# A change to a kernel

A Trainium2 kernel in raw Bass. Each change is traced through the code before it is run; then its result is given, and at the end why.

## The inputs

From the reference program:

~~~python
D_MODEL = 1024
BATCH = 1
SEQ = 1024
DEPTH = 1
CHUNK = 64
Q_BLOCK = 128
HEAD_DIM = 64
DA_HEADS = 4
DA_VDIM = 2 * HEAD_DIM
DA_QK_WIDTH = DA_HEADS * 2 * HEAD_DIM
DA_WIDTH = DA_HEADS * DA_VDIM
SB_HEADS = 8
SB_WIDTH = SB_HEADS * HEAD_DIM
MIX_WIDTH = DA_WIDTH + SB_WIDTH
IN_WIDTH = 2 * DA_QK_WIDTH + DA_WIDTH + 3 * SB_WIDTH
ROPE_THETA = 500000.0
ROPE_DIM = HEAD_DIM // 4
PEER_HEADS = 8
PEER_QDIM = 256
PEER_HALF = PEER_QDIM // 2
N_KEYS = 128
N_EXPERTS = N_KEYS * N_KEYS
PEER_TOPK = 16
PEER_TOKEN_BLOCK = 128
EPS = 1e-6
kernel_name = "hybrid_diffattn_stickbreaking_peer"
_drawn_inputs = setup_inputs
def setup_inputs(seed: int = 0) -> dict:
    key = jax.random.key(seed)
    ks = jax.random.split(key, 12)
    f32 = jnp.float32
    nrm = lambda k, shp, sc: jax.random.normal(k, shp, f32) * sc
    return {
        "x": nrm(ks[0], (BATCH, SEQ, D_MODEL), 1.0),
        "norm1_g": 1.0 + nrm(ks[1], (DEPTH, D_MODEL), 0.02),
        "w_in": nrm(ks[2], (DEPTH, D_MODEL, IN_WIDTH), D_MODEL ** -0.5),
        "da_qk_norm_g": 1.0 + nrm(ks[3], (DEPTH, 2, HEAD_DIM), 0.02),
        "da_lambda": nrm(ks[4], (DEPTH, 4, HEAD_DIM), 0.1),
        "da_subln_g": 1.0 + nrm(ks[5], (DEPTH, DA_VDIM), 0.02),
        "w_out": nrm(ks[6], (DEPTH, MIX_WIDTH, D_MODEL), MIX_WIDTH ** -0.5),
        "norm2_g": 1.0 + nrm(ks[7], (DEPTH, D_MODEL), 0.02),
        "peer_wq": nrm(ks[8], (DEPTH, D_MODEL, PEER_HEADS * PEER_QDIM), D_MODEL ** -0.5),
        "peer_keys": nrm(ks[9], (DEPTH, PEER_HEADS, 2, N_KEYS, PEER_HALF), PEER_HALF ** -0.5),
        "peer_u": nrm(ks[10], (DEPTH, N_EXPERTS, D_MODEL), D_MODEL ** -0.5),
        "peer_v": nrm(ks[11], (DEPTH, N_EXPERTS, D_MODEL), PEER_HEADS ** -0.5),
    }
def setup_inputs(seed=0):
    import zlib
    import numpy as np
    out = dict(_drawn_inputs(seed))
    spreads = {}
    factors = {'da_lambda': 126.824, 'da_subln_g': 2.898, 'norm2_g': 4.259}
    for name, (base, spread) in spreads.items():
        noise = np.random.default_rng([zlib.crc32(name.encode()), seed]).standard_normal(out[name].shape)
        drawn = base * np.exp(spread * noise) if base else spread * noise
        out[name] = __import__('jax').numpy.asarray(drawn.astype(out[name].dtype))
    for name, factor in factors.items():
        out[name] = (out[name] * factor).astype(out[name].dtype)
    return out
~~~

## The kernel

This version passes the check below. Parts that the changes do not touch are left out, as marked.

~~~python
import concourse.bass as bass
from concourse import mybir
from contextlib import ExitStack
F = mybir.dt.float32
R = mybir.dt.float32r
U32 = mybir.dt.uint32
ACT = mybir.ActivationFunctionType
ALU = mybir.AluOpType
AX = mybir.AxisListType
P = 128
T = 1024
D = 1024
C = D // P
TB = T // P
HALF = 512
PEER_HEADS = 8
K = 16
NK = 128
PICKS = PEER_HEADS * K
GB = 2
# ... lines 21 to 23 left out
def project(nc, a_hi, a_lo, ident, iota, neg_half, ident_d, iota_d, cos_d, sin_d, x_d, norm_g_d, w_d, qk_g_d,
            q_hi_d, q_lo_d, k_hi_d, k_lo_d, v_d, mask_raw, mask, unit, lam, sub_g, mask_da_d, mask_sb_d, lam_d, sub_g_d, first_pair, pair_in):
    G = 6
    ITEMS = 8
    HD = 64
    NH = HALF // HD
    ROT = HD // 4 // 2
    with ExitStack() as c:
        def sb(name, shape, dt=F):
            return c.enter_context(nc.sbuf_tensor(name, shape, dt))
        def sem(name):
            return c.enter_context(nc.semaphore(name))
# ... lines 36 to 97 left out
        def _(sp):
# ... lines 99 to 112 left out
            def store(n):
# ... lines 114 to 116 left out
                if what[0] == "v":
                    cols = slice(0, HALF) if what == "va" else slice(HALF, D)
                    sp.dma_start(v_d[k * P:(k + 1) * P, cols], st[:, m % 2]).then_inc(v_out[m % 2], 16)
                    return
                cols = slice((k % 2) * HALF, (k % 2) * HALF + HALF)
                pair = k // 2 + (4 if what[1] == "b" else 0)
                hi_d, lo_d = (q_hi_d, q_lo_d) if what[0] == "q" else (k_hi_d, k_lo_d)
                sp.dma_start(hi_d[pair][:, cols], st_hi[:, m % 2].bitcast(F)).then_inc(qk_out[m % 2], 16)
                sp.wait_ge(st_lo_ok, m + 1)
                sp.dma_start(lo_d[pair][:, cols], st_lo[:, m % 2].bitcast(F)).then_inc(qk_out[m % 2], 16)
# ... lines 127 to 332 left out
                    dve.tensor_tensor(t[0], q1, co, ALU.mult)
                    dve.tensor_tensor(t[1], q2, si, ALU.mult)
                    dve.tensor_tensor(t[2], q2, co, ALU.mult)
                    dve.tensor_tensor(t[3], q1, si, ALU.mult).then_inc(rot_mul, 1)
                    dve.wait_ge(rot_mul, m + 1)
                    dve.tensor_tensor(q1, t[0], t[1], ALU.subtract)
                    dve.tensor_tensor(q2, t[2], t[3], ALU.add).then_inc(rot_ok, 1)
            store_lows(0, 2 * ITEMS)
            dve.tensor_copy(unit[:, :], ident[:, :])
            dve.tensor_copy(mask[:, :, :], mask_raw[:, :, :])
            store_lows(2 * ITEMS, len(stores))
        @block.tensor
        def _(pe):
            def turn_x(tb):
                pe.wait_ge(xs_ok, tb + 1)
                if tb >= 2:
                    pe.wait_ge(lo_ok, tb - 1)
                for ch in range(C):
                    last = pe.transpose(tr_ps[:, tb % 2, ch], x[:, tb % 4, ch * P:(ch + 1) * P], ident[:, :])
                last.then_inc(tr_ok, 1)
            def item(g, k):
                n = ITEMS * g + k
                if 4 <= n < 4 + 2 * ITEMS:
                    pe.wait_ge(copied, n - 3)
                if n >= 4 + 2 * ITEMS:
                    pe.wait_ge(st_ok, stores_until(n - 4))
                    if (n - 4) // ITEMS in (3, 4):
                        pe.wait_ge(st_lo_ok, lows_until("qb" if (n - 4) // ITEMS == 3 else "kb", (n - 4) % ITEMS))
                s = g % 2
                if g in (3, 4):
                    wide = slice((k % 2) * HALF, (k % 2) * HALF + HALF)
                    cols = slice(k // 2 * P, k // 2 * P + P)
                    passes = [(w[:, s, ch, cols], a[:, ch, wide]) for ch in range(C)
                              for w, a in ((w_hi, a_hi), (w_hi, a_lo), (w_lo, a_hi))]
                else:
                    rows = slice(k * P, (k + 1) * P)
                    passes = [(a[:, ch, rows], w[:, s, ch]) for ch in range(C)
                              for a, w in ((a_hi, w_hi), (a_lo, w_hi), (a_hi, w_lo))]
                for m, (l, r) in enumerate(passes):
                    if n == 0 and m % 6 == 0:
                        pe.wait_ge(w_first_lo if m < 12 else w_lo_ok, m // 6 % 2 + 1)
                    last = pe.matmul(pr_ps[:, n % 4], l, r, start=m == 0, stop=m == len(passes) - 1)
                last.then_inc(pr_ok, 1)
            def turn_heads(which, pair):
                pe.wait_ge(rot_ok, 2 * which + 2)
                if pair >= 2:
                    pe.wait_ge(st_lo_ok, lows_until("ka" if which else "qa", 2 * (pair - 2) + 1))
                elif which:
                    pe.wait_ge(st_lo_ok, lows_until("qa", 2 * (pair + 2) + 1))
                for tb in range(TB):
                    last = pe.transpose(tr_ps[:, pair % 2, tb],
                                        qk[:, which, tb, pair * P:(pair + 1) * P], ident[:, :])
                last.then_inc(qt_ok, 1)
            pe.wait_ge(small_in, 32)
            for tb in range(TB):
                turn_x(tb)
                if tb >= 1:
                    pe.wait_ge(lo_ok, tb)
                    item(0, tb - 1)
            for g in range(G):
                if g:
                    pe.wait_ge(w_lo_ok, 4 * g + 2)
                for k in range(ITEMS - 1 if g == 0 else 0, ITEMS):
                    if g == 0:
                        pe.wait_ge(lo_ok, k + 1)
                    item(g, k)
                    if g in (2, 3) and k % 2:
                        turn_heads(g - 2, k // 2)
EXPERT_SIGNALS = (
    "u_in", "u_hi_ok", "u_lo_ok", "q_ok", "top_ok3", "sc_out", "hid_ok", "gate_mm", "gate_ok", "dotted0",
    "late_dotted0", "last_out0", "hid_out0", "pick_ok", "v_in", "a_in0", "g_in", "gated", "v_hi_ok", "v_lo_ok",
    "v_lo_first", "act_hi_ok", "act_lo_ok", "act_lo_first", "x_in3", "small_in3",
    "first_lo_pool", "w_in3", "w_hi_ok3", "w_lo_ok3", "pr_ok3",
    "h_added", "h_out", "ss_ok3", "var_ok3", "rstd_ok3", "xs_ok3", "tr_ok3", "hi_ok3", "lo_ok3", "sc_ok",
    "eight_ok", "rest_ok3", "sc_sb", "score_in", "hid_mm", "hot_ok", "col_ok", "table_ok", "stage_out0",
    "ranked", "looked", "exped", "turned", "tables", "kept", "found_in0", "late_in0", "h_in", "part_ok",
    "acc_added", "seeded", "found4_in0", "found4_in1", "found4_in2", "found4_in3", "picked0", "first_copied",
    "out_ok", "acc_in0", "dotted1", "late_dotted1", "last_out1", "hid_out1", "a_in1", "first_lo_dve",
    "stage_out1", "found_in1", "found_odd_in0", "found_odd_in1", "late_in1", "picked1", "acc_in1",
)
class Shared:
    def __init__(self, nc, c, sem):
        self.banks = c.enter_context(nc.psum_tensor("banks", [P, 8, HALF], F))
        COLS, J, DENSE = 2, 4, TB - GB
        with ExitStack() as routing:
            def sb(name, shape, dt=F):
                return routing.enter_context(nc.sbuf_tensor(name, shape, dt))
            self.gain = sb("gain3", [P, D])
            self.w_raw = sb("w_raw3", [P, C, HALF])
            self.xs = sb("xs", [P, 2, D])
            self.keysT = sb("keysT", [P, 2 * PEER_HEADS, NK])
            self.w_hi = sb("w_hi3", [P, 2, C, HALF], R)
            self.w_lo = sb("w_lo3", [P, 2, C, HALF], R)
            self.h = sb("h", [P, TB, D])
            self.key_top = self.h[:, 0].rearrange("p (b n k) -> p b n k", b=4, k=K)
            self.key_ix = self.h[:, 1].bitcast(U32).rearrange("p (b n k) -> p b n k", b=4, k=K)
        with ExitStack() as experts:
            def sb(name, shape, dt=F):
                return experts.enter_context(nc.sbuf_tensor(name, shape, dt))
            self.u_raw = sb("u_raw", [P, C, P])
            self.u_hi, self.u_lo = [], []
            for n in range(2):
                self.u_hi.append(sb(f"u_hi{n}", [P, C, P], R))
                self.u_lo.append(sb(f"u_lo{n}", [P, C, P], R))
            self.row_hot = sb("row_hot", [P, 2, 8, NK])
            self.found_odd = sb("found_odd", [P, GB, D])
            self.hid = sb("hid", [P, 2, TD])
            self.row_t = sb("row_t", [P, P])
            self.col_t = sb("col_t", [P, P])
            self.g_t = sb("g_t", [P, P])
            sb("rest_of_row", [P, P])
            self.score = sb("score", [P, 2 * PEER_HEADS, NK])
            self.found = sb("found", [P, GB, D])
            self.stage = sb("stage", [P, 2, NK, 64])
            self.top = sb("top", [P, PEER_HEADS, 2, K])
            self.top_ix = sb("top_ix", [P, PEER_HEADS, 2, K], U32)
            self.top_ixf = sb("top_ixf", [P, PEER_HEADS, 2, K])
            self.pick_part = sb("pick_part", [P, 2, PEER_HEADS, K], U32)
            self.expert = sb("expert", [P, 2, PEER_HEADS, K])
            self.best = sb("best", [P, PEER_HEADS, K])
            self.pick = sb("pick", [P, PEER_HEADS, K], U32)
            self.share = sb("share", [P, PEER_HEADS, K])
            self.pick_u = sb("pick_u", [P, GB, PICKS], U32)
            self.pick_share = sb("pick_share", [P, GB, PICKS])
        with ExitStack() as last:
            def sb(name, shape, dt=F):
                return last.enter_context(nc.sbuf_tensor(name, shape, dt))
            a_hi01 = sb("act_hi01", [P, COLS, TD], R)
            a_lo01 = sb("act_lo01", [P, COLS, TD], R)
            self.acc = sb("acc", [P, DENSE, D])
            found3 = sb("found4_3", [P, GB, D])
            found1 = sb("found4_1", [P, GB, D])
            found0 = sb("found4_0", [P, GB, D])
            self.v_raw = sb("v_raw", [P, COLS, D])
            with ExitStack() as low:
                a_lo00 = low.enter_context(nc.sbuf_tensor("act_lo00", [P, COLS, TD], R))
            self.act_first = sb("act_first", [P, COLS, TD])
            act1 = sb("act_in1", [P, COLS, TD])
            self.gate_in = sb("gate_in", [P, TD // 64, J, 64])
            act0 = sb("act_in0", [P, COLS, TD])
            a_hi1 = sb("act_hi1", [P, J, TD], R)
            a_lo1 = sb("act_lo1", [P, J, TD], R)
            sb("rest_of_stage", [P, 512])
            a_hi00 = sb("act_hi00", [P, COLS, TD], R)
        c.enter_context(nc.sbuf_tensor("room", [P, 33920], F))
        def small(name, shape):
            return c.enter_context(nc.sbuf_tensor(name, shape, F))
        self.tick3 = small("tick3", [P, 4])
        self.ss = small("ss3", [P, TB])
        self.rstd = small("rstd3", [P, TB])
        self.total = small("total", [P, 2, PEER_HEADS])
        self.tick = small("tick", [P, 1])
        self.lag = (6, 11)
        self.late = (7, 12)
        self.act_in = (act0, act1)
        self.a_hi = ((a_hi00[:, :, :], a_hi01[:, :, :]), (a_hi1[:, 0:COLS], a_hi1[:, COLS:J]))
        self.a_lo = ((a_lo00[:, :, :], a_lo01[:, :, :]), (a_lo1[:, 0:COLS], a_lo1[:, COLS:J]))
# ... lines 490 to 499 left out
        self.dotted = [sem("dotted0"), sem("dotted1")]
        self.late_dotted = [sem("late_dotted0"), sem("late_dotted1")]
        self.last_out = [sem("last_out0"), sem("last_out1")]
        self.hid_out = [sem("hid_out0"), sem("hid_out1")]
        self.pick_ok = sem("pick_ok")
        self.v_in = sem("v_in")
        self.a_in = [sem("a_in0"), sem("a_in1")]
# ... lines 507 to 509 left out
        self.v_lo_ok = sem("v_lo_ok")
        self.v_lo_first = sem("v_lo_first")
# ... lines 512 to 514 left out
def route(nc, block, sem, m, a_hi, a_lo, x_first, ident, x_d, w_out_d, norm_g_d, wq_d, keysT_d, h_d, uT_d, score_d):
# ... lines 516 to 520 left out
    rest = xs[:, 1, 0:HALF].rearrange("p (b n) -> p b n", b=4)
# ... lines 522 to 530 left out
    first_lo = [sem("first_lo_pool"), sem("first_lo_dve")]
# ... lines 532 to 554 left out
    def _(sp):
# ... lines 556 to 570 left out
        for tb in range(TB):
            sp.wait_ge(added, TB + tb + 1)
            sp.dma_start(h_d[tb * P:(tb + 1) * P, :], h[:, tb]).then_inc(h_out, 16)
# ... lines 574 to 654 left out
    def _(dve):
# ... lines 656 to 694 left out
        def first_eight(key):
# ... lines 696 to 700 left out
            for b in range(4):
                last = dve.match_replace(rest[:, b], top[:, b, key, 0:8], sc_ps[:, 0, b], LOW)
# ... lines 703 to 705 left out
        def second_eight(key):
            reached(rest_ok, key + 1, 2)
            for b in range(4):
                last = dve.max(top[:, b, key, 8:16], rest[:, b])
            last.then_inc(eight_ok, 1)
            reached(eight_ok, 2 * key + 2, 3)
            for b in range(4):
                last = dve.max_index(top_ix[:, b, key, 8:16], top[:, b, key, 8:16], rest[:, b])
# ... lines 714 to 725 left out
    def _(pe):
        def out_item(g, tb):
# ... lines 728 to 730 left out
            rows = slice(tb * P, (tb + 1) * P)
            passes = [(a[:, ch, rows], w[:, g % 2, ch]) for ch in range(C)
# ... lines 733 to 746 left out
        def query_item(n):
# ... lines 748 to 751 left out
            cols = slice(k // 2 * P, k // 2 * P + P)
            passes = [(w[:, g % 2, ch, cols], a[:, ch, wide]) for ch in range(C)
# ... lines 754 to 786 left out
def hidden(nc, block, sem, m, x_hi, x_lo, x_first, iota, iota16, ident, side_hot, uT_d, u_d, v_d, score_d, hid_d, gate_d,
# ... lines 788 to 793 left out
    PARTS = 4
# ... lines 795 to 803 left out
    LATE = m.late
    COLS = 2
# ... lines 806 to 809 left out
    found = (m.found, m.found_odd)
# ... lines 811 to 831 left out
    stage_out = [sem("stage_out0"), sem("stage_out1")]
# ... lines 833 to 838 left out
    found_in = [[sem("found_in0"), sem("found_odd_in0")], [sem("found_in1"), sem("found_odd_in1")]]
    dotted = m.dotted
    late_in = [sem("late_in0"), sem("late_in1")]
    late_dotted = m.late_dotted
    def ranked_at(tb):
        if isinstance(tb, int) and tb < EARLY:
            return SHORT * tb
        return SHORT * EARLY + RANKS * (tb - EARLY)
    def late(g):
# ... lines 848 to 851 left out
    def _(sp):
        def load_u(j):
            sp.dma_start(u_raw[:, :, :], uT_d[bass.ds(j, 1)].rearrange("o p c i -> p (o c) i"))\
                .then_inc(u_in, 16)
        def load_scores(tb):
            sp.dma_start(score[:, :, :],
                         score_d[bass.ds(tb - EARLY, 1)].rearrange("o t (h n) -> t (o h) n", n=NK))\
                .then_inc(score_in, 16)
        def store_gates(tb, s, n):
            cols = slice(n * NK // PARTS, (n + 1) * NK // PARTS)
            sp.wait_ge(gate_ok, (tb - GB) * SLOTS + s + PER)
            sp.dma_start(gate_d[bass.ds(2 * (tb - GB) + s // PER, 1), :, cols].rearrange("o i j t -> i (o j) t"),
                         stage[:, s // PER, cols]).then_inc(stage_out[s // PER], 16)
        def load_first_rows():
# ... lines 866 to 869 left out
            for x, rows in ((0, m.act_first), (1, m.act_in[1])):
                sp.dma_start(rows[:, :, :], hid_d[COLS * x:COLS * x + COLS].rearrange("j i t -> i j t"))\
                    .then_inc(m.a_in[x], 16)
        def load_first():
            sp.dma_start(m.gate_in[:, 0:EARLY_Q], gate_d[0:EARLY_Q, :, 0:2 * COLS].rearrange("q i j t -> i q j t"))\
                .then_inc(m.g_in, 16)
            sp.dma_start(m.v_raw[:, :, :], v_d[0:COLS].rearrange("j i d -> i j d")).then_inc(m.v_in, 16)
            for g in range(GB):
                sp.wait_ge(late_dotted[g], LATE[g])
            sp.dma_start(m.found4[1][:, :, :], v_d[COLS:2 * COLS].rearrange("j i d -> i j d"))\
                .then_inc(m.v_in, 16)
        def body(tb, phase, ahead, last):
            for s in range(SLOTS):
# ... lines 883 to 892 left out
                sp.dma_start(hid_d[bass.ds(j, 1)].rearrange("o i t -> i (o t)"),
# ... lines 894 to 896 left out
                elif s < PARTS and phase > GB:
# ... lines 898 to 909 left out
    def _(act):
        def exponents(tb):
            act.wait_ge(ranked, ranked_at(tb) + (5 if isinstance(tb, int) and tb < EARLY else 10))
# ... lines 913 to 925 left out
        def high_first():
            for x, rows in ((0, m.act_first), (1, m.act_in[1])):
# ... lines 928 to 931 left out
                act.activation(m.a_hi[0][x][:, :, 0:EARLY_T], rows[:, :, 0:EARLY_T],
                               ACT.Copy).then_inc(m.a_hi_ok, 1)
        def high_first_v():
            act.wait_ge(m.v_in, 32)
            for j in range(2 * COLS):
                act.activation(x_hi[:, j], (m.v_raw if j < COLS else m.found4[1])[:, j % COLS],
# ... lines 938 to 972 left out
        for g in range(GB):
            act.wait_ge(dotted[g], PICKS - LATE[g])
            act.wait_ge(late_dotted[g], LATE[g])
        act.activation(pick_act[:, :, :], pick_act[:, :, :], ACT.Gelu).then_inc(m.pick_ok, 1)
    @block.gpsimd
    def _(pool):
# ... lines 979 to 982 left out
        def gather(g, n):
            if n >= 2:
                pool.wait_ge(dotted[g], n - 1)
            elif n == 0:
                pool.wait_ge(kept, g + 1)
            pool.indirect_dma_start(found[n % 2][:, g], None, u_d,
                                    bass.IndirectOffsetOnAxis(ap=pick_u[:, g, n:n + 1], axis=0))\
                .then_inc(found_in[g][n % 2], 16)
        def gather_late(g, n):
            if n:
                pool.wait_ge(late_dotted[g], n)
            else:
                pool.wait_ge(looked, LOOKS * blocks)
            k = PICKS - LATE[g] + n
            pool.indirect_dma_start(late(g), None, u_d,
                                    bass.IndirectOffsetOnAxis(ap=pick_u[:, g, k:k + 1], axis=0))\
                .then_inc(late_in[g], 16)
        def body(tb, phase, last):
            for s in range(SLOTS):
                j = tb * SLOTS + s
                for g in range(GB):
                    if LAG[g] <= j < LAG[g] + PICKS - LATE[g]:
# ... lines 1005 to 1016 left out
        pool.tensor_tensor(x_lo[:, 2], m.found4[1][:, 0], x_hi[:, 2].bitcast(F),
                           ALU.subtract).then_inc(m.v_lo_ok, 1)
    @block.vector
    def _(dve):
# ... lines 1021 to 1034 left out
        def short(tb):
            return isinstance(tb, int) and tb < EARLY
# ... lines 1037 to 1212 left out
        def dot(g, n):
            dve.wait_ge(found_in[g][n % 2], 16 * (n // 2 + 1))
            dve.scalar_tensor_tensor(out=found[n % 2][:, g], in0=found[n % 2][:, g], scalar=1.0, in1=x_first[:, g],
                                     op0=ALU.mult, op1=ALU.mult,
                                     accum_out=pick_act[:, g, bass.ds(n, 1)]).then_inc(dotted[g], 1)
        def dot_late(g, n):
            k = PICKS - LATE[g] + n
            dve.wait_ge(late_in[g], 16 * (n + 1))
            dve.scalar_tensor_tensor(out=late(g), in0=late(g), scalar=1.0, in1=x_first[:, g],
                                     op0=ALU.mult, op1=ALU.mult,
                                     accum_out=pick_act[:, g, k:k + 1]).then_inc(late_dotted[g], 1)
        def first_lows():
            for j in (0, 1, 3):
                dve.wait_ge(m.v_hi_ok, j + 1)
                dve.tensor_tensor(x_lo[:, j], (m.v_raw if j < COLS else m.found4[1])[:, j % COLS],
                                  x_hi[:, j].bitcast(F), ALU.subtract).then_inc(m.v_lo_first, 1)
        def first_gates():
            for x, rows in ((0, m.act_first), (1, m.act_in[1])):
                dve.wait_ge(m.a_in[x], 16)
                dve.wait_ge(m.g_in, 16)
                a = rows[:, :, 0:EARLY_T].rearrange("p j (q t) -> p j q t", t=STAGE)
                dve.tensor_tensor(a, a, m.gate_in[:, 0:EARLY_Q, COLS * x:COLS * x + COLS]
# ... lines 1235 to 1307 left out
def load_pair(sp, n, buffers, q_hi_d, q_lo_d, k_hi_d, k_lo_d, loaded):
    HD = 64
    q_both, k_hi, k_lo = buffers
    for part in range(2):
        rows = slice(part * HD, part * HD + HD)
        for half, q_d in enumerate((q_hi_d, q_lo_d)):
            here = slice(half * HD, half * HD + HD)
            sp.dma_start(q_both[here, part].bitcast(F), q_d[n][rows]).then_inc(loaded, 16)
            sp.dma_start(k_hi[here, part].bitcast(F), k_hi_d[n][rows]).then_inc(loaded, 16)
            sp.dma_start(k_lo[here, part].bitcast(F), k_lo_d[n][rows]).then_inc(loaded, 16)
def attend(nc, ident, neg_half, mask, unit, lam, sub_g, mix_hi, mix_lo, q_hi_d, q_lo_d, k_hi_d, k_lo_d,
           v_d, first_pair, pair_in, w_first, first_in, w_out_d):
    HEADS_A = 4
    HEADS_B = 8
    HD = 64
# ... lines 1323 to 1335 left out
    with ExitStack() as c:
        def sb(name, shape, dt=F):
            return c.enter_context(nc.sbuf_tensor(name, shape, dt))
        def sem(name):
            return c.enter_context(nc.semaphore(name))
# ... lines 1341 to 1368 left out
        v_in = [sem("v_in_a"), sem("v_in_b")]
# ... lines 1370 to 1411 left out
        def _(sp):
            def load(n):
                load_pair(sp, n, pairs[n % 2], q_hi_d, q_lo_d, k_hi_d, k_lo_d, qk_in[n % 2])
            def load_v(half):
                cols = slice(half * HALF, (half + 1) * HALF)
                sp.dma_start(v[:, :, cols], v_d[:, cols].rearrange("(b p) n -> p b n", p=P)).then_inc(v_in[half], 16)
            load_v(0)
            load(1)
            load_v(1)
# ... lines 1421 to 1440 left out
        def _(act):
# ... lines 1442 to 1507 left out
            def mix_high_b(k):
                h, half = k // 2, k % 2
                rows = slice((h % 2) * HD, (h % 2) * HD + HD)
                act.wait_ge(pvb_ok, pieces_before(units_b, 4 * k + 4))
                act.activation(mix_hi[rows, 4 + h // 2, half * HALF:(half + 1) * HALF], o_half(k)[rows, :],
# ... lines 1513 to 1526 left out
        def _(dve):
# ... lines 1528 to 1608 left out
            def mix_low_b(k):
                h, half = k // 2, k % 2
                rows = slice((h % 2) * HD, (h % 2) * HD + HD)
                s = slice(half * HALF, (half + 1) * HALF)
                dve.wait_ge(hib_ok, k + 1)
                dve.tensor_tensor(mix_lo[rows, 4 + h // 2, s], o_half(k)[rows, :],
                                  mix_hi[rows, 4 + h // 2, s].bitcast(F), ALU.subtract).then_inc(lob_ok, 1)
# ... lines 1616 to 1627 left out
        def _(pe):
# ... lines 1629 to 1682 left out
            for u in range(NA + 3):
# ... lines 1684 to 1688 left out
                if 2 <= u <= NA + 1:
                    pe.wait_ge(w_ok, u - 1)
                    turn(units, u - 2, prob[:, (u - 2) % 3, 0], wT_ok, t_ok)
                if u == NA:
                    pe.wait_ge(p_ok, 2 * NA - 1)
                    scores_b(0)
                    scores_b(1)
                if u == 3:
                    pe.wait_ge(v_in[0], 16)
                if u >= 3:
                    values_a(u - 3)
                for half in range(2):
                    if u >= TB + 5 and (u - 5 - 2 * half) % TB == 0:
                        turn_head((u - 5) // TB - 1, half)
            def values_b(n):
                h, i = units_b[n]
                k = 2 * h + i // 4
                both = slice(HALF + h // 2 * P, HALF + h // 2 * P + P)
                if i % 4 == 0 and k >= 2:
                    pe.wait_ge(lob_ok, k - 1)
                out = o_half(k)[:, (i % 4) * P:(i % 4) * P + P]
                for m, blocks in enumerate(pieces(i)):
                    at = pieces_before(units_b, n) + m
                    pe.wait_ge(wTb_ok, at + 1)
                    for j, b in enumerate(blocks):
                        last = pe.matmul(out, v[:, b, both], wT[:, at % 4, j],
                                         start=b == 0, stop=b == i)
                    last.then_inc(pvb_ok, 1)
            pe.wait_ge(wT_ok, ALL_A)
            pe.wait_ge(v_in[1], 16)
            for n in range(1, NB + 2):
                if 3 <= n + 1 < NB:
                    scores_b(n + 1)
                if 1 <= n <= NB:
                    pe.wait_ge(a_ok, n)
                    turn(units_b, n - 1, take[:, TAKE[(n - 1) % 3]], wTb_ok, tb_ok)
                if n == 2:
                    pe.wait_ge(o_ok, NA)
                if n == 6:
                    pe.wait_ge(lo_ok, 2 * HEADS_A)
                if n >= 2:
                    values_b(n - 2)
                if n in (3, 5):
                    turn_head(HEADS_A - 1, n // 2 - 1)
def weigh(nc, block, sem, m, v_hi, v_lo, v_d, hid_d, gate_d, h_d, pick_v, pick_act, out_d):
    J = 4
    HALVES = 2
    STAGE = 64
    GROUPS = NK // J
    TURNS = GROUPS // 2
    COLS = J // HALVES
    DENSE = TB - GB
    PICK = PICKS // GROUPS
    BANKS = 2
    EARLY_Q = TD // STAGE - 1
    EARLY_T = EARLY_Q * STAGE
    acc, v_raw, act_in, gate_in, a_hi, a_lo = m.acc, m.v_raw, m.act_in, m.gate_in, m.a_hi, m.a_lo
    found = m.found4
    part = m.banks[:, 0:4].rearrange("p (s h) n -> p s (h n)", h=2)
    first_sum = m.banks[:, 4:8].rearrange("p (b h) n -> p b (h n)", h=2)
    h_in = sem("h_in")
    v_in = m.v_in
    a_in = m.a_in
    g_in = m.g_in
    gated = m.gated
    v_hi_ok = m.v_hi_ok
    v_lo_ok = m.v_lo_ok
    a_hi_ok = m.a_hi_ok
    a_lo_ok = m.a_lo_ok
    part_ok = sem("part_ok")
    added = sem("acc_added")
    seeded = sem("seeded")
    found_in = [sem(f"found4_in{n}") for n in range(PICK)]
    picked = [sem("picked0"), sem("picked1")]
    copied = sem("first_copied")
    out_ok = sem("out_ok")
    acc_in = [sem("acc_in0"), sem("acc_in1")]
    ALL_STEPS = TB * 16
    rest = [m.gate_in.rearrange("p q j t -> p (q j t)")[:, n * D:(n + 1) * D] for n in range(3)]
    rest += [v_raw[:, n] for n in range(COLS)] + [act_in[0].rearrange("p j t -> p (j t)")[:, 0:D]]
# ... lines 1769 to 1779 stand in the diff
                sp.wait_ge(a_lo_ok, HALVES * g + x)
            elif x:
                sp.wait_ge(a_lo_ok, 1 + HALVES)
            else:
                sp.wait_ge(gated, 2 * HALVES)
                sp.wait_ge(m.last_out[0], 16)
            sp.dma_start(act_in[x][:, :, :], hid_d[bass.ds(J * g + COLS * x, COLS)].rearrange("j i t -> i j t"))\
                .then_inc(a_in[x], 16)
        def load_gates(g):
            sp.wait_ge(gated, HALVES * (g + 1))
            sp.dma_start(gate_in[:, :, :, :], gate_d[:, :, bass.ds(J * g, J), :].rearrange("q i j t -> i q j t"))\
                .then_inc(g_in, 16)
        def store_last(n):
            cols = slice(n * NK // 4, (n + 1) * NK // 4)
            sp.dma_start(gate_d[TD // STAGE - 1, :, cols], m.stage[:, 1, cols]).then_inc(m.last_out[n > 0], 16)
        def load_rest(n):
            if n == 0:
                sp.wait_ge(gated, HALVES * (GROUPS + 1))
            elif n == 3:
                sp.wait_ge(v_lo_ok, HALVES * GROUPS - 1)
            elif n == 5:
                sp.wait_ge(a_lo_ok, HALVES * GROUPS)
            sp.dma_start(rest[n], h_d[(GB + n) * P:(GB + n + 1) * P]).then_inc(acc_in[n >= 3], 16)
        sp.wait_ge(m.gate_ok, DENSE * 16)
        for n in range(4):
            store_last(n)
        load_v(1, 0)
        for s in range(2):
            sp.wait_ge(m.hid_out[s], 16 * ALL_STEPS // 2)
        load_act(1, 1)
# ... lines 1810 to 1820 stand in the diff
        load_gates(3)
        load_v(3, 0)
        load_act(3, 1)
        with sp.Fori(1, TURNS - 1) as p:
            for s in range(2):
                g = 2 * p + s
                load_v(g + 1, 1)
                load_act(g + 2, 0)
                load_gates(g + 2)
                load_v(g + 2, 0)
                load_act(g + 2, 1)
        load_v(GROUPS - 1, 1)
        for n in range(DENSE):
            load_rest(n)
        for n in range(DENSE):
            if n == DENSE - 1:
                for b in range(GB):
                    sp.wait_ge(copied, DENSE + b + 1)
                    sp.dma_start(out_d[b * P:(b + 1) * P, :], found[0][:, b]).then_inc(out_ok, 16)
            sp.wait_ge(added, DENSE * (GROUPS - 1) + n + 1)
            sp.dma_start(out_d[(GB + n) * P:(GB + n + 1) * P, :], acc[:, n]).then_inc(out_ok, 16)
        sp.wait_ge(out_ok, 16 * TB)
    @block.scalar
    def _(act):
        def high(g, s):
            for x in range(HALVES):
                act.wait_ge(v_in, 16 * (HALVES * g + x + 1))
                if isinstance(g, int) and g == 1:
                    act.wait_ge(m.last_out[0], 16)
# ... lines 1850 to 1856 stand in the diff
        for x, rows in ((0, m.act_first), (1, act_in[1])):
            act.wait_ge(gated, HALVES + x + 1)
            act.activation(a_hi[0][x][:, :, EARLY_T:], rows[:, :, EARLY_T:], ACT.Copy).then_inc(a_hi_ok, 1)
        high(1, 1)
        with act.Fori(1, TURNS) as p:
            high(2 * p, 0)
            high(2 * p + 1, 1)
    @block.gpsimd
    def _(pool):
        def gather(k):
            for b in range(GB):
# ... lines 1868 to 1873 stand in the diff
                    pool.wait_ge(v_lo_ok, 1)
                else:
                    for g in range(GB):
                        pool.wait_ge(m.dotted[g], PICKS - m.late[g])
                        pool.wait_ge(m.late_dotted[g], m.late[g])
                pool.indirect_dma_start(found[k % PICK][:, b], None, v_d.rearrange("j i d -> (j i) d"),
                                        bass.IndirectOffsetOnAxis(ap=pick_v[:, b, k:k + 1], axis=0))\
                    .then_inc(found_in[k % PICK], 16)
        def gathers(g, place):
            if g == 1:
                if place:
                    gather(place - 1)
            elif g == 2:
                gather(3 + place)
            elif g <= PICK + 2:
                gather(7 + 5 * (g - 3) + place)
                if place == 3:
                    gather(7 + 5 * (g - 3) + 4)
            else:
                gather(PICK * g - 1 + place)
        for x, rows in ((0, m.act_first), (1, act_in[1])):
            pool.wait_ge(a_hi_ok, HALVES + x + 1)
            pool.tensor_tensor(a_lo[0][x][:, :, EARLY_T:], rows[:, :, EARLY_T:],
                               a_hi[0][x][:, :, EARLY_T:].bitcast(F), ALU.subtract).then_inc(a_lo_ok, 1)
        for g in range(1, GROUPS):
            s = g % 2
            for x in range(HALVES):
# ... lines 1901 to 1907 stand in the diff
                pool.tensor_tensor(a_lo[s][x], act_in[x][:, :, :], a_hi[s][x].bitcast(F),
                                   ALU.subtract).then_inc(a_lo_ok, 1)
                gathers(g, 2 * x + 1)
        gather(PICKS - 1)
    @block.vector
    def _(dve):
        def gates(g, x):
            dve.wait_ge(a_in[x], 16 * (g + 1))
            dve.wait_ge(g_in, 16 * (g + 1))
            a = act_in[x][:, :, :].rearrange("p j (q t) -> p j q t", t=STAGE)
            dve.tensor_tensor(a, a, gate_in[:, :, COLS * x:COLS * x + COLS].rearrange("p q j t -> p j q t"),
                              ALU.mult).then_inc(gated, 1)
        def last_gates(x):
            rows = act_in[1] if x else m.act_first
            dve.wait_ge(m.gate_ok, DENSE * 16)
            a = rows[:, :, EARLY_T:]
            dve.tensor_tensor(a, a, m.stage[:, 1, COLS * x:COLS * x + COLS], ALU.mult).then_inc(gated, 1)
        def add(g, n):
            dve.wait_ge(part_ok, DENSE * g + n + 1)
            if isinstance(g, int) and g == 0:
                dve.tensor_copy(acc[:, n], part[:, n % BANKS]).then_inc(added, 1)
                return
            if isinstance(g, int) and g == GROUPS - 1:
                dve.wait_ge(copied, n + 1)
            dve.tensor_tensor(acc[:, n], acc[:, n], part[:, n % BANKS], ALU.add).then_inc(added, 1)
        def pick(k, n, turn):
            dve.wait_ge(found_in[n], 16 * GB * (turn + 1))
            for b in range(GB):
                if not (isinstance(k, int) and k == 0):
                    dve.wait_ge(picked[b], k)
                dve.scalar_tensor_tensor(out=first_sum[:, b], in0=found[n][:, b],
                                         scalar=pick_act[:, b, bass.ds(k, 1)], in1=first_sum[:, b],
                                         op0=ALU.mult, op1=ALU.add).then_inc(picked[b], 1)
        def add_pick(g, n):
            pick(PICK * g + n, n, g)
        def group(g, left):
            add(g, 0)
            add_pick(g, 0)
            add(g, 1)
            if left >= 1:
                gates(g + 1, 1)
            add(g, 2)
            add_pick(g, 1)
            add(g, 3)
            add_pick(g, 2)
            add(g, 4)
            if left >= 2:
                gates(g + 2, 0)
            add(g, 5)
            add_pick(g, 3)
        def group_of(count, g, first):
            def next_pick(n):
                if n < count:
                    pick(first + n, (first + n) % PICK, (first + n) // PICK)
            add(g, 0)
            next_pick(0)
            add(g, 1)
            gates(g + 1, 1)
            add(g, 2)
            next_pick(1)
            add(g, 3)
            next_pick(2)
            add(g, 4)
            gates(g + 2, 0)
            next_pick(3)
            add(g, 5)
            next_pick(4)
        add(0, 0)
        for x in range(HALVES):
            last_gates(x)
        add(0, 1)
        dve.wait_ge(m.pick_ok, 1)
        dve.tensor_tensor(pick_act[:, :, :], pick_act[:, :, :], m.pick_share[:, :, :], ALU.mult).then_inc(seeded, 1)
        add(0, 2)
        gates(1, 0)
        add(0, 3)
# ... lines 1984 to 1990 stand in the diff
        group_of(PICK, 1, 0)
        for g in range(2, PICK + 2):
            group_of(PICK + 1, g, PICK + (PICK + 1) * (g - 2))
        with dve.Fori(PICK // 2 + 1, TURNS - 1) as p:
            group(2 * p, 2)
            group(2 * p + 1, 2)
        group(GROUPS - 2, 1)
        def add_rest(n):
            dve.wait_ge(acc_in[n >= 3], 16 * 3)
            dve.wait_ge(added, DENSE * (GROUPS - 2) + n + 1)
            dve.tensor_tensor(acc[:, n], acc[:, n], rest[n], ALU.add).then_inc(copied, 1)
        add_rest(0)
        for n in range(DENSE):
            add(GROUPS - 1, n)
            if n + 1 < DENSE:
                add_rest(n + 1)
            if n < PICK:
                add_pick(GROUPS - 1, n)
            elif n == PICK:
                for b in range(GB):
                    dve.wait_ge(picked[b], PICKS)
                    dve.tensor_copy(found[0][:, b], first_sum[:, b]).then_inc(copied, 1)
    @block.tensor
    def _(pe):
        def group(g, s):
            for n in range(DENSE):
                pe.wait_ge(added, DENSE * g + n - BANKS + 1)
                rows = slice(n * P, (n + 1) * P)
                for j in range(J):
                    if n == 0 and j % COLS == 0:
                        pe.wait_ge(v_lo_ok, HALVES * g + j // COLS)
                        pe.wait_ge(a_lo_ok, HALVES * (g + 1) + j // COLS)
                    h, l = a_hi[s][j // COLS][:, j % COLS, rows], a_lo[s][j // COLS][:, j % COLS, rows]
                    vh, vl = v_hi[:, J * s + j], v_lo[:, J * s + j]
                    for k, (a, v) in enumerate(((h, vh), (h, vl), (l, vh))):
                        for y in range(2):
                            cols = slice(y * HALF, (y + 1) * HALF)
                            last = pe.matmul(part[:, n % BANKS, cols], a, v[:, cols],
                                             start=j == 0 and k == 0, stop=j == J - 1 and k == 2)
                last.then_inc(part_ok, 1)
        def group_first():
            for n in range(DENSE):
                if n < BANKS:
                    pe.wait_ge(m.hid_ok, ALL_STEPS - 1 + n)
                else:
                    pe.wait_ge(added, n - BANKS + 1)
                if n == DENSE - 1:
                    pe.wait_ge(a_lo_ok, 1 + HALVES)
                rows = slice(n * P, (n + 1) * P)
                for j in range(J):
                    x = j // COLS
                    if n == 0:
                        pe.wait_ge(v_hi_ok, j + 1)
                        pe.wait_ge(m.a_lo_first if x else a_lo_ok, 1)
                    h, l = a_hi[0][x][:, j % COLS, rows], a_lo[0][x][:, j % COLS, rows]
                    for k, (a, v) in enumerate(((h, v_hi[:, j]), (l, v_hi[:, j]), (h, v_lo[:, j]))):
                        if n == 0 and k == 2:
                            pe.wait_ge(v_lo_ok if j == 2 else m.v_lo_first, (1, 2, 1, 3)[j])
                        for y in range(2):
                            cols = slice(y * HALF, (y + 1) * HALF)
                            last = pe.matmul(part[:, n % BANKS, cols], a, v[:, cols],
                                             start=j == 0 and k == 0, stop=j == J - 1 and k == 2)
                last.then_inc(part_ok, 1)
        group_first()
        group(1, 1)
        with pe.Fori(1, TURNS) as p:
            group(2 * p, 0)
            group(2 * p + 1, 1)
def layer(nc, x, norm1_g, w_in, qk_norm_g, lam, subln_g, w_out, norm2_g, wq, keysT, uT, u, v, ident_d, iota_d,
          mask_da_d, mask_sb_d, cos_d, sin_d, out):
    def dram(name, shape):
        return nc.dram_tensor(name, shape, F, kind="Internal").ap()
    q_hi_d = dram("q_hi_d", [8, P, T])
    q_lo_d = dram("q_lo_d", [8, P, T])
    k_hi_d = dram("k_hi_d", [8, P, T])
    k_lo_d = dram("k_lo_d", [8, P, T])
    val_d = dram("val_d", [T, D])
    h_d = dram("h_d", [T, D])
    score_d = dram("score_d", [TB // 2, P, 2 * PEER_HEADS * NK])
    hid_d = dram("hid_d", [NK, P, TD])
    gate_d = dram("gate_d", [TD // 64, P, NK, 64])
    with ExitStack() as outer:
        pick_v = outer.enter_context(nc.sbuf_tensor("pick_v", [P, GB, PICKS], U32))
        pick_act = outer.enter_context(nc.sbuf_tensor("pick_act", [P, GB, PICKS], F))
        with ExitStack() as c:
            def sb(name, shape, dt=F):
# ... lines 2077 to 2107 left out
            def sem(name):
                return signals[name]
# ... lines 2110 to 2112 left out
            with nc.Block() as block:
                route(nc, block, sem, m, side_hi, side_lo, x_first, ident, x, w_out, norm2_g, wq, keysT, h_d, uT,
# ... lines 2115 to 2117 left out
                weigh(nc, block, sem, m, side_hi, side_lo, v, hid_d, gate_d, h_d, pick_v, pick_act, out)
# ... lines 2119 to 2160 left out
~~~

## The check

Each version is built for the chip and then run in the instruction-level simulator with its race detector on. The run must end, and the outputs must be finite and agree with the reference within bounds. A version can fail by a data race, a semaphore race, a deadlock, NaN or inf, wrong values, a read of memory that it has not written, or a refusal by the build. The simulator fills memory that was never written with NaN and refuses most reads of bytes that still belong to an earlier tile.

## Change 1, to the kernel above

~~~diff
--- before.py
+++ after.py
@@ -1769,11 +1769,15 @@
     @block.sync
     def _(sp):
         def load_v(g, x):
-            if isinstance(g, int) and g == 1 and x == 0:
-                sp.wait_ge(m.v_lo_first, COLS)
+            if isinstance(g, int) and g == 1:
+                if x == 0:
+                    sp.wait_ge(m.v_lo_first, COLS)
+            elif isinstance(g, int) and g == 2 and x == 0:
+                sp.wait_ge(v_lo_ok, HALVES)
             else:
                 sp.wait_ge(v_lo_ok, HALVES * (g - 1) + x + 1)
-            sp.dma_start(v_raw[:, :, :], v_d[bass.ds(J * g + COLS * x, COLS)].rearrange("j i d -> i j d"))\
+            rows = found[3] if isinstance(g, int) and g == 1 and x else v_raw
+            sp.dma_start(rows[:, :, :], v_d[bass.ds(J * g + COLS * x, COLS)].rearrange("j i d -> i j d"))\
                 .then_inc(v_in, 16)
         def load_act(g, x):
             if not (isinstance(g, int) and g == 1):
@@ -1810,11 +1814,14 @@
         load_act(1, 0)
         load_gates(1)
         load_v(1, 1)
-        sp.dma_start(found[3][:, :, :], h_d[0:GB * P].rearrange("(b p) d -> p b d", p=P)).then_inc(h_in, 16)
+        for g in range(GB):
+            sp.wait_ge(m.dotted[g], PICKS - m.late[g])
+            sp.wait_ge(m.late_dotted[g], m.late[g])
+        sp.dma_start(found[2][:, :, :], h_d[0:GB * P].rearrange("(b p) d -> p b d", p=P)).then_inc(h_in, 16)
         sp.wait_ge(m.last_out[1], 48)
+        load_v(2, 0)
         load_act(2, 0)
         load_gates(2)
-        load_v(2, 0)
         load_act(2, 1)
         load_v(2, 1)
         load_act(3, 0)
@@ -1850,7 +1857,8 @@
                     act.wait_ge(m.last_out[1], 48)
                 else:
                     act.wait_ge(part_ok, DENSE * (g - 1))
-                act.activation(v_hi[:, J * s + COLS * x:J * s + COLS * x + COLS], v_raw[:, :, :],
+                rows = found[3] if isinstance(g, int) and g == 1 and x else v_raw
+                act.activation(v_hi[:, J * s + COLS * x:J * s + COLS * x + COLS], rows[:, :, :],
                                ACT.Copy).then_inc(v_hi_ok, 1)
                 act.wait_ge(gated, HALVES * (g + 1) + x + 1)
                 act.activation(a_hi[s][x], act_in[x][:, :, :], ACT.Copy).then_inc(a_hi_ok, 1)
@@ -1868,6 +1876,8 @@
                 if k >= PICK:
                     pool.wait_ge(picked[b], k - PICK + 1)
                 elif k == PICK - 1:
+                    pool.wait_ge(v_lo_ok, HALVES + 1)
+                elif k == 2:
                     pool.wait_ge(seeded, 2)
                 elif k == 1:
                     pool.wait_ge(m.v_lo_first, J - 1)
@@ -1901,7 +1911,8 @@
                 q = HALVES * g + x
                 pool.wait_ge(v_hi_ok, q + HALVES + 1)
                 cols = slice(J * s + COLS * x, J * s + COLS * x + COLS)
-                pool.tensor_tensor(v_lo[:, cols], v_raw[:, :, :], v_hi[:, cols].bitcast(F),
+                rows = found[3] if g == 1 and x else v_raw
+                pool.tensor_tensor(v_lo[:, cols], rows[:, :, :], v_hi[:, cols].bitcast(F),
                                    ALU.subtract).then_inc(v_lo_ok, 1)
                 gathers(g, 2 * x)
                 pool.wait_ge(a_hi_ok, q + HALVES + 1)
@@ -1984,7 +1995,7 @@
         gates(1, 1)
         add(0, 4)
         dve.wait_ge(h_in, 16)
-        dve.tensor_copy(first_sum[:, :, :], found[3][:, :, :]).then_inc(seeded, 1)
+        dve.tensor_copy(first_sum[:, :, :], found[2][:, :, :]).then_inc(seeded, 1)
         add(0, 5)
         gates(2, 0)
         dve.wait_ge(seeded, 2)
~~~

### Trace

1. The diff, hunk by hunk.
 - Hunk 1: `load_v(1, 1)` loses its wait and fills `found[3]` instead of `v_raw`. `load_v(2, 0)` now waits `v_lo_ok` for `HALVES`. `v_in` is still the semaphore for all of them.
 - Hunk 2: the load of `h_d` goes to `found[2]` behind new waits on `dotted` and `late_dotted`. `load_v(2, 0)` moves ahead of `load_act(2, 0)`.
 - Hunk 3: ScalarE's `high(1, 1)` reads `found[3]` for x=1.
 - Hunk 4: gather 3 waits `v_lo_ok` for `HALVES + 1`, gather 2 waits `seeded` for 2.
 - Hunk 5: the GpSimd subtract reads `found[3]` for g=1, x=1.
 - Hunk 6: the seed copy reads `found[2]`.

2. Legality and space. `found3` is `[P, GB, D]` and `v_raw` is `[P, COLS, D]`, both [128, 2, 1024] float32, so the shapes agree. No buffer is added. ScalarE and GpSimd read SBUF here and no new PSUM operand appears.

3. Is `found[3]` free when `load_v(1, 1)` writes it? In the `last` stack, taking TD as 768, `act_hi01` and `act_lo01` take 1536 floats each and `acc` takes 6144, so `found4_3` spans floats 9216 to 11264. In the `experts` stack, that range holds `hid` (9216 to 10752) and the four row buffers `row_t`, `col_t`, `g_t`, `rest_of_row` (10752 to 11264). SP has already passed `sp.wait_ge(m.hid_out[s], 16 * ALL_STEPS // 2)` for both s, which drains the stores of `hid`. It has also passed `sp.wait_ge(m.gate_ok, DENSE * 16)`, which follows the last gate matmul. The lines using `row_t`, `col_t` and `g_t` are left out, but they appear to feed those gates. On the printed lines this place raises no fault.

4. `v_lo_ok` counts. The hidden phase gives one increment, from `x_lo[:, 2]`. In `weigh`, g=1 x=0 makes 2, g=1 x=1 makes 3, and g=2 x=0 makes 4. Gather 3 overwrites `found[3]` after `v_lo_ok` reaches 3. That subtract itself waited `v_hi_ok` for q + 3 = 6, the sixth ScalarE increment (four in `high_first_v`, then two), so both readers of `found[3]` are done. `load_v(2, 0)` overwrites `v_raw` after 2, which is the x=0 subtract of group 1, the last reader of `v_raw`. Both thresholds are right for the data. `load_v(2, 1)` keeps 2·1+1+1 = 4, also right.

5. `found[2]`. Its definition lies among the left-out lines. Before the change gather 2 wrote it behind the final counts of `dotted` and `late_dotted`, and the load of `h_d` now stands behind the same counts. Gather 2 now waits `seeded` for 2. The first increment is the `pick_act` product and the second is `dve.tensor_copy(first_sum[:, :, :], found[2][:, :, :])`, so the copy has read the rows before the gather writes. `h_in` reaches 16 once.

6. Could gather 2's new wait close a cycle? It is issued in `gathers(1, 3)`, at the end of GpSimd's group 1. The copy needs `gates(1, 1)`, `add(0, 4)` and `h_in`. `gates(1, 1)` needs `load_act(1, 1)`, which waits `a_lo_ok` for 3, an increment made before GpSimd's group loop. `add(0, 4)` needs PE's first group, whose last row block waits `a_lo_ok` for 3 as well. `h_in` needs only SP's waits on dots. None of these needs GpSimd beyond gather 2, so no deadlock appears here.

7. SP's wait in `load_v(2, 0)`, now before `load_act(2, 0)`: `v_lo_ok` of 2 needs `v_in` 48 and ScalarE's x=0 copy. ScalarE also waits `last_out`, incremented by stores already issued. It is satisfiable, and nothing in it needs `load_act(2, 0)`.

8. Who may raise `v_in`, and who waits at which value? `load_first` issues two loads, and `act.wait_ge(m.v_in, 32)` waits for both in full. `load_v(1, 0)` lifts the total from 32 to 48 and `load_v(1, 1)` from 48 to 64. ScalarE in `high(1, 1)` executes `act.wait_ge(v_in, 16 * (HALVES * g + x + 1))`: 48 for x=0, 64 for x=1. Before the change `load_v(1, 1)` waited `v_lo_ok` for 2. That count needs the x=0 subtract, which needs the x=0 `v_hi` copy, which needs `v_in` 48. So the second load was never issued before the first had landed and been waited on.

9. Does another wait still give that order? Between the two loads SP passes these:
 - `hid_out` full counts, from stores of `hid`;
 - `a_lo_ok` 3 in `load_act(1, 1)`, from GpSimd's subtract of the tail columns, which waits `a_hi_ok` 3 set by ScalarE before `high(1, 1)`;
 - `gated` 4 and `last_out[0]` 16 in `load_act(1, 0)`, from `last_gates` and the first store of the stage;
 - `gated` 4 again in `load_gates(1)`.
 None follows a wait on `v_in` 48. The path from `load_v(1, 0)`'s completion to `load_v(1, 1)`'s issue is gone.

10. Does one SP queue give it? The Trainium skill's DMA page says that a DMA's 16 increments come from up to 16 engines finishing independently, and that completion is not FIFO per issuing engine. It warns that two DMAs in flight sharing one semaphore can let an early threshold pass on the later DMA's increments. Concretely, with 12 increments from `load_v(1, 0)` and 4 from `load_v(1, 1)`, `v_in` stands at 48. ScalarE then reads `v_raw` while part of it is still arriving. The wait at 48 can be met by different increments.

11. The next pair. `load_v(2, 0)` waits only for `v_lo_ok` 2, which proves that `load_v(1, 0)` landed and says nothing of `load_v(1, 1)`. The intervening waits are the dots and `last_out[1]` 48, which do not follow `v_in` 64. So 64 may be met by a mixture of the loads into `found[3]` and `v_raw`, and ScalarE's x=1 read of `found[3]` is exposed the same way. From `load_v(2, 1)` on, `v_lo_ok` 4 implies that (2, 0) was consumed, and the chain is ordered again.

12. Other shared counters: `g_in` still has one load between waits, through `gated`, and each `a_in[x]` likewise. `h_in` has one increment set. These hold.

13. Weighing. The address reuse, the subtract thresholds, the gather waits and the deadlock question all close on printed lines or show no fault there. What stands out is `v_in`: two loads on one counter may be in flight at once at two places, with ScalarE waiting at the value between them. The missing order is there on every schedule, and the first wait concerned is 48 in `high(1, 1)`. A stale read of `v_raw` would be its consequence and ranks second. The forecast is that a semaphore race on `v_in` is reported.

Verdict before the run: it fails with a semaphore race (chance of passing: 7 in 100).

### Result

The version failed with a semaphore race.

~~~text
SemaphoreRace: Activation (I-21872) waits for semaphore $187 v_in >= 48, which can be met by SP (I-21692) (incremented it to 48) and also by SP (I-21702) (incremented it to 64): on hardware the wait may pass after either.
~~~

## Trying a fix

Steps 8 to 11 found this: Activation's `v_in` wait for 48 can be met by SP's load to 48, `load_v(1, 0)`, or to 64, `load_v(1, 1)`. The `found[3]` load needs its own counter, which also mends the wait for 64; idle `acc_in[0]` adds no semaphore.

~~~diff
--- before.py
+++ after.py
@@ -1779,5 +1779,5 @@
             rows = found[3] if isinstance(g, int) and g == 1 and x else v_raw
             sp.dma_start(rows[:, :, :], v_d[bass.ds(J * g + COLS * x, COLS)].rearrange("j i d -> i j d"))\
-                .then_inc(v_in, 16)
+                .then_inc(v_in if rows is v_raw else acc_in[0], 16)
         def load_act(g, x):
             if not (isinstance(g, int) and g == 1):
@@ -1852,5 +1852,8 @@
         def high(g, s):
             for x in range(HALVES):
-                act.wait_ge(v_in, 16 * (HALVES * g + x + 1))
+                if isinstance(g, int) and g == 1:
+                    act.wait_ge(acc_in[0] if x else v_in, 16 if x else 16 * (HALVES + 1))
+                else:
+                    act.wait_ge(v_in, 16 * (HALVES * g + x))
                 if isinstance(g, int) and g == 1:
                     act.wait_ge(m.last_out[0], 16)
@@ -2008,5 +2011,5 @@
         group(GROUPS - 2, 1)
         def add_rest(n):
-            dve.wait_ge(acc_in[n >= 3], 16 * 3)
+            dve.wait_ge(acc_in[n >= 3], 16 * (4 if n < 3 else 3))
             dve.wait_ge(added, DENSE * (GROUPS - 2) + n + 1)
             dve.tensor_tensor(acc[:, n], acc[:, n], rest[n], ALU.add).then_inc(copied, 1)
~~~

`load_v(2, 0)` now raises `v_in` to 64 after `v_lo_ok` 2, which follows ScalarE's wait for 48. The three `load_rest` loads on `acc_in[0]` come after `load_v(2, 1)`, whose wait for `v_lo_ok` 4 follows ScalarE's wait for 16, so the final count is 64. The risks are these shifted counts and the earlier write of `found[2]`, whose place is left out. The counts agree on paper, so a pass is likely. Chance of passing: 83 in 100.

The patched version passed the check.

The pass confirms that `found[3]`'s load on `acc_in[0]` and the shifted counts satisfy the check; the patched version was not run on a chip. The patch cures the fault and gives up neither the earlier load nor the overlap, since no wait was added on SP. The first three `add_rest` calls now count that load too, which is long consumed by then. No printed line calls for another mend. The placement of `found[2]` rests on left-out lines.

## Why change 1 failed

A wait for a count of DMA increments is sound only if every increment it did not count is ordered after the wait, or after the increments it counted. Before the change, SP's wait for `v_lo_ok` 2 gave that order, because the group-1 x=0 subtract follows ScalarE's wait on the first load.

A chip could read stale rows too: the Trainium skill's DMA page says two DMAs in flight on one semaphore can let a threshold pass early, with stale data observed on trn2. No chip run of this kernel is shown.

The trace in hindsight. The forecast before the run was right, by the right cause. Steps 8 to 10 decided it.

Step 9 is false in "which waits `a_hi_ok` 3": group 1's x=0 increment of `a_lo_ok` is the fourth, as PE waits 4 for it, so the third is the tail subtract at x=1, which waits `HALVES + x + 1` = 4. The order concluded still holds, since both tail copies precede `high(1, 1)`.

Step 6 is false in "`h_in` needs only SP's waits on dots": the load also stands behind earlier SP waits, such as `gated` 4 in `load_gates(1)`. It also overstates what `add(0, 4)` needs: that call waits `part_ok` for 5, so the sixth row block and its wait are not on its path. The conclusion of no deadlock stands.

Step 11 is false in "which proves that `load_v(1, 0)` landed": `v_lo_ok` 2 rests on the wait for 48, which by step 10 can pass before that load has landed. The exposure at 64 in step 11 is not named by the message; the patched version lacks it, since the load into `found[3]` no longer raises `v_in`. Steps 3 and 5 lean on left-out lines; the patched version's pass reports no fault there.

To carry over. When a DMA load is moved to a new buffer and its wait is dropped, check that the new load is still ordered after the wait for the earlier load on the same semaphore, or after that load's own increments. Freeing the buffer does not free the counter.
